# A change to a kernel

A Trainium2 kernel in Tile. Each change is traced through the code before it is run; then its result is given, and at the end why.

## The inputs

From the reference program:

~~~python
D_MODEL = 1024
BATCH = 1
SEQ = 256
DEPTH = 1
GRID_W = 64
CTX_LEN = 256
NORM_EPS = 1e-6
N_MOD = 6
NA_HEADS = 16
NA_HEAD_DIM = 64
NA_WIDTH = NA_HEADS * NA_HEAD_DIM
NA_KH = 8
NA_KW = 16
ROPE_BASE = 10000.0
SSD_WIDTH = 2 * D_MODEL
SSD_HEAD_DIM = 64
SSD_HEADS = SSD_WIDTH // SSD_HEAD_DIM
SSD_GROUPS = 4
SSD_STATE = 128
SSD_CONV = 5
SSD_CHUNK = 128
SSD_XBC = SSD_WIDTH + 2 * SSD_GROUPS * SSD_STATE
N_EXPERTS = 16
EXPERT_FF = 2048
EC_CAPACITY_FACTOR = 2
IN_COLS = 3 * NA_WIDTH + SSD_WIDTH + SSD_XBC + 2 * SSD_HEADS + 2 * D_MODEL
DEPTH_2 = 2
HEAD_DIM = 64
A_HEADS = 4
A_VDIM = 2 * HEAD_DIM
B_HEADS = 8
B_BRANCHES = ((128, 1), (512, 4), (2048, 16))
B_BLOCK = 128
C_HEADS = 16
C_Q_RANK = 384
C_KV_RANK = 256
C_NOPE = 64
C_ROPE = 32
C_VDIM = 64
C_SCALE = (C_NOPE + C_ROPE) ** -0.5
IDX_HEADS = 8
IDX_DIM = 64
IDX_ROPE = 32
TOPK_MAX = 256
Q_BLOCK = 128
D_FF = 4 * D_MODEL
PLE_DIM = 256
ROPE_THETA = 10000.0
EPS = 1e-6
N_EVEN = (DEPTH_2 + 1) // 2
F32 = jnp.float32
def setup_inputs(seed=0):
    out = dict(first_inputs(seed))
    for name, value in second_inputs(seed + 1).items():
        if name != "x":
            out[name + "_2"] = value
    return out
def setup_inputs(seed=0):
    import zlib
    import numpy as np
    out = dict(_drawn_inputs(seed))
    spreads = {}
    factors = {'norm_post_ffn': 3.268,
     'na_rpb': 7.136,
     'ssd_d_skip': 4.442,
     'g_cq_2': 2.743,
     'g_ckv_2': 5.435}
    for name, (base, spread) in spreads.items():
        noise = np.random.default_rng([zlib.crc32(name.encode()), seed]).standard_normal(out[name].shape)
        drawn = base * np.exp(spread * noise) if base else spread * noise
        out[name] = jnp.asarray(drawn.astype(out[name].dtype))
    for name, factor in factors.items():
        out[name] = (out[name] * factor).astype(out[name].dtype)
    return out
~~~

## The kernel

This version passes the check below. Parts that the changes do not touch are left out, as marked.

~~~python
import math
from contextlib import ExitStack
import numpy as np
import concourse.bass as bass
import concourse.tile as tile
from concourse import mybir
from concourse._compat import with_exitstack
F32 = mybir.dt.float32
F32R = mybir.dt.float32r
AF = mybir.ActivationFunctionType
OP = mybir.AluOpType
AX = mybir.AxisListType
PSUM = bass.MemoryType.PSUM
NEG = -1e30
class Streams:
    class Item:
        pass
    def __init__(self):
        self.now, self.live = 0.0, []
    def add(self, gen, rank):
        it = self.Item()
        it.gen, it.rank, it.wake, it.cond, it.done = gen, rank, self.now, None, False
        self.live.append(it)
        return it
# ... lines 25 to 47 left out
class Weights:
    class Piece:
        pass
    def __init__(self, nc, st, pool, raws, cuts, lat=3.5, pool_every=0):
        self.nc, self.st, self.pool, self.raws, self.cuts, self.lat = nc, st, pool, raws, cuts, lat
        self.blocks, self.order, self.loaded, self.cut, self.live = [], [], 0, 0, 0
        self.pool_every, self.raw_pool = pool_every, pool
    def plan(self, W, r0, kt, c0, n, uses=2, g=4, s=2, raw=False):
        parts = []
        for q in range(0, kt, g):
            k = min(g, kt - q)
            b = len(self.blocks)
            self.blocks.append([W[r0 + q * 128:r0 + (q + k) * 128, c0:c0 + n].rearrange("(k p) n -> p k n", p=128), k, n, None])
            for i in range(0, k, s):
                pc = self.Piece()
                pc.block, pc.s, pc.kk, pc.left, pc.hi, pc.raw = b, i, min(s, k - i), uses, None, raw
                pc.idx = len(self.order)
                self.order.append(pc)
                parts.append((q + i, pc.kk, pc))
        return parts
    def load(self):
        while self.loaded < min(self.order[self.cut].block + self.raws, len(self.blocks)):
            blk = self.blocks[self.loaded]
            raw = self.raw_pool.tile([128, 2048], F32, name=f"wraw{self.loaded}", tag="wraw", bufs=self.raws)
            blk[3] = raw[:, :blk[1] * blk[2]].rearrange("p (k n) -> p k n", k=blk[1])
            self.nc.sync.dma_start(blk[3], blk[0])
            self.loaded += 1
    def pump(self):
        nc = self.nc
        while self.cut < len(self.order) and self.live < self.cuts:
# ... lines 78 to 85 left out
            hi, lo = (self.pool.tile([128, 1024], F32R, name=f"w{p}{self.cut}", tag="w" + p, bufs=self.cuts) for p in "hl")
# ... lines 87 to 93 left out
            self.live += 1
    def get(self, pc):
        yield lambda: self.has(pc)
        if pc.ready > self.st.now:
            yield pc.ready - self.st.now
    def has(self, pc):
        self.pump()
        return pc.hi is not None
    def use(self, pc):
        pc.left -= 1
        if not pc.left and not pc.raw:
            self.live -= 1
            self.pump()
P = dict(swq=1, side=(1, 3), d1a=2, raws1=3, cuts1=4, d2a=25, dl=20, lowu=1, pe1=0, raws2=2, cuts2=3, ering=15, eringx=2, ekeep=1, raws=3, cuts=5, pe3=0, d4=16, d2=12, d1=4, depth=3,
# ... lines 108 to 110 left out
def tile_kernel(ctx: ExitStack, tc: tile.TileContext, A, out, dbg=None):
# ... lines 112 to 114 left out
    def nm(s):
        uid[0] += 1
        return f"{s}_{uid[0]}"
    def dump(key, ap, dst=None):
        if key in dbg:
            nc.gpsimd.dma_start(dbg[key] if dst is None else dst(dbg[key]), ap)
    def phase(name, es, side=None):
        return es.enter_context(tc.tile_pool(name=name, bufs=1, side=side, reuse_waits="tile"))
    cst = phase("cst", ctx)
    st = Streams()
    ready = set()
    cx = {}
    L = {}
    def has(*keys):
        return lambda: all(k in ready for k in keys)
    def psum_phase(es, **banks):
        cx["psum"] = es.enter_context(tc.tile_pool(name="psum", bufs=1, space=PSUM, reuse_waits="tile"))
        cx["banks"] = banks
    def heap_phase(name, es, side=None, **bufs):
        cx["heap"] = phase(name, es, side)
        cx["bufs"] = bufs
    def bank(tag, *shape):
        return cx["psum"].tile([128] + list(shape or (512,)), F32, name=nm(tag), tag=tag, bufs=cx["banks"][tag])
    def buf(kb, shape, dt=F32):
        return cx["heap"].tile([128] + list(shape), dt, name=nm(f"d{kb}"), tag=f"d{kb}", bufs=cx["bufs"][f"d{kb}"])
    def pair(kb, kt, n=128):
        return tuple(buf(kb, (kt, n), F32R) for _ in range(2))
    def low(shape, dt=F32):
        return cx["low"].tile([128] + list(shape), dt, name=nm("dl"), tag="dl", bufs=P["dl"])
    def low_pair():
        return tuple(low((4, 128), F32R) for _ in range(2))
    def tagged(tag, shape, bufs, dt=F32):
        return cx["heap"].tile([128] + list(shape), dt, name=nm(tag), tag=tag, bufs=bufs)
    def col(n=1, bufs=16):
        return cst.tile([128, n], F32, name=nm("col"), tag=f"col{n}", bufs=bufs)
    pin = tc.keep_in_program_order
    def late(*a):
        return pin(dma(*a))
    dma = nc.gpsimd.dma_start if P["swq"] else nc.scalar.dma_start
    tri = cst.tile([128, 6, 128], F32, name="tri")
    nc.scalar.dma_start(tri, A["tri"])
    ident, m_gt, m_lt, m_le, m_ge, ones = (tri[:, i, :] for i in range(6))
    nhalf = cst.tile([128, 1], F32, name="nhalf")
    nc.gpsimd.memset(nhalf, -0.5)
    eps1024 = cst.tile([128, 1], F32, name="eps1024")
    nc.gpsimd.memset(eps1024, 1024e-6)
    def mm(out, lhsT, rhs, start, stop, rate=1.7e-3):
        nc.tensor.matmul(out, lhsT, rhs, start=start, stop=stop)
        st.now += rate * rhs.free_size()
    def tr(out, in_):
        nc.tensor.transpose(out, in_, ident)
        st.now += 0.11
    def mm3(ps, ah, al, bh, bl, first, last):
        nc.tensor.matmul(ps, ah, bh, start=first, stop=False)
        nc.tensor.matmul(ps, ah, bl, start=False, stop=False)
        nc.tensor.matmul(ps, al, bh, start=False, stop=last)
        st.now += 3 * max(0.213, 0.422e-3 * bh.free_size())
    def put(hi, lo, src):
        nc.scalar.activation(hi, src, AF.Copy)
        nc.vector.tensor_tensor(lo, src, hi.bitcast(F32), op=OP.subtract)
    def pool_tt(out, a, b, op):
        nc.gpsimd.tensor_tensor(out, a, b, op=op)
    def silu(dst, x, tmp):
        nc.scalar.activation(tmp, x, AF.Tanh, scale=0.5)
        nc.vector.scalar_tensor_tensor(tmp, tmp, 1.0, x, op0=OP.add, op1=OP.mult)
        nc.vector.tensor_scalar(dst, tmp, 0.5, None, op0=OP.mult)
    def sq_sum(src, n, dst):
        nc.scalar.activation(cst.tile([128, 1024], F32, name=nm("junk"), tag="junk", bufs=1)[:, 0:n], src, AF.Square, accum_out=dst)
    def rstd(src, n):
        ss, t, r = col(), col(), col()
        sq_sum(src, n, ss)
        nc.vector.tensor_scalar(t, ss, 1.0 / n, 1e-6, op0=OP.mult, op1=OP.add)
        nc.gpsimd.tensor_tensor(r, t, nhalf, op=OP.pow)
        return r
    def rstd32(halves):
        ss, s, q = col(2), col(), col()
        for c, y in enumerate(halves):
            sq_sum(y, 512, ss[:, c:c + 1])
        yield 1.5
        nc.vector.scalar_tensor_tensor(s, ss[:, 0:1], ss[:, 1:2], eps1024, op0=OP.add, op1=OP.add)
        nc.gpsimd.tensor_tensor(q, s, nhalf, op=OP.pow)
        yield 0.6
        return q
    def resid(dst, halves, grow, tmp=None):
        q = yield from rstd32(halves)
        for c, y in enumerate(halves):
            cols = slice(c * 512, c * 512 + 512)
            d = tmp() if tmp else tagged("rt", (512,), 2)
            nc.vector.scalar_tensor_tensor(d, y, q, grow[:, cols], op0=OP.mult, op1=OP.mult)
            nc.vector.tensor_tensor(dst[:, cols], dst[:, cols], d, op=OP.add)
            yield 1.6
    def row(pool, src, n, name, **kw):
        t = pool.tile([128, n], F32, name=name, **kw)
        late(t, bass.AP(tensor=src.tensor, offset=src.offset, ap=[[0, 128], [1, n]]))
        return t
    def lin(sp, kt0, n, parts, ps, first=True, last=True, wait=None):
        wts = cx["wts"]
        for i, (q, kk, pc) in enumerate(parts):
            yield from wts.get(pc)
            if wait:
                yield has(*[wait(q + j) for j in range(kk)])
            for j in range(kk):
                mm3(ps[:, :n], sp[0][:, kt0 + q + j, :], sp[1][:, kt0 + q + j, :], pc.hi[:, j, :], pc.lo[:, j, :],
                    first and i + j == 0, last and i == len(parts) - 1 and j == kk - 1)
            wts.use(pc)
            yield 0
    def plan(W, r0, KT, c0, ncols, n=512, **kw):
        return [cx["wts"].plan(W, r0, KT, c0 + c, min(n, ncols - c), **kw) for c in range(0, ncols, n)]
    def several(gens, depth, key, rank):
        active = []
        for g in gens:
            yield lambda: sum(not a.done for a in active) < depth
            active.append(st.add(g, rank))
        yield lambda: all(a.done for a in active)
        ready.add(key)
    res = phase("res", ctx)
    x1 = [res.tile([128, 1024], F32, name=f"x1_{t}") for t in range(2)]
    early = ExitStack()
    cx["wts"] = Weights(nc, st, phase("w1", early), P["raws1"], P["cuts1"], pool_every=P["pe1"])
    cx["low"] = phase("low", early)
    psum_phase(early, L=4, tp=2, S=2)
    heap_phase("h1", early, d2=P["d2a"], d1=P["d1a"])
    pre = phase("pre", early)
    cx["wts"].raw_pool = phase("w1r", early)
    W = A["w_in"]
    XBC0, DT0, GATE0 = 5120, 8192, 8256
    def plan_T(c0, ncols):
        return plan(W, 0, 8, c0, ncols, 256, uses=1, g=8, s=4)
    def plan_nat(c0, ncols, uses):
        return plan(W, 0, 8, c0, ncols, uses=uses)
    def plan_ada(blk):
        L["ada", blk] = plan(A["w_ada"], 0, 8, blk * 512, 512, uses=1, g=4, s=4, raw=True)[0]
    for blk in (2, 0, 3, 1):
        plan_ada(blk)
    L["dt"] = plan_T(DT0, 128)
    L["B"] = plan_T(XBC0 + 2048, 512)
    L["C"] = plan_T(XBC0 + 2560, 512)
    def plan_xs(g):
        L["xs", g] = plan_T(XBC0 + g * 512, 512)
    def plan_z(g):
        L["z", g] = plan_nat(3072 + g * 512, 512, 1)[0]
        plan_ada(4 + 2 * g)
        plan_ada(5 + 2 * g)
    def plan_br(g):
        L["br", g] = plan(A["w_br_ssd"], g * 512, 4, 0, 1024, uses=1)
    ORDER = ["xs0", "xs1", "z0", "br0", "xs2", "z1", "br1", "xs3", "z2", "br2", "gate2", "z3", "br3"]
    for what in ORDER:
        if what == "gate2":
            L["gate2"] = plan_nat(GATE0 + 1024, 1024, 1)
        else:
            dict(xs=plan_xs, z=plan_z, br=plan_br)[what[:-1]](int(what[-1]))
    for hf in range(2):
        for i, x in enumerate("qkv"):
            L[x, hf] = plan_nat(i * 1024 + hf * 512, 512, 1)[0]
    L["gate1"] = plan_nat(GATE0, 1024, 2)
    for hf in range(2):
        L["br_na", hf] = plan(A["w_br_na"], hf * 512, 4, 0, 1024)
    L["w_out"] = plan(A["w_out"], 0, 8, 0, 1024)
    cc = pre.tile([128, 8, 2], F32, name="cc")
    nc.scalar.dma_start(cc, A["cc"])
    cz = pre.tile([128, 8, 32], F32, name="cz")
    nc.gpsimd.memset(cz, 0.0)
    silu(cz[:, :, 0:2], cc, pre.tile([128, 8, 2], F32, name="cct"))
    bada = res.tile([128, 48], F32, name="bada")
    nc.scalar.dma_start(bada, A["b_ada_cols"])
    mod = res.tile([128, 48, 2], F32, name="mod")
    gpre = res.tile([128, 2, 8], F32, name="gpre")
    nc.scalar.dma_start(gpre, A["n_pre_cols"])
    gs2, rrow = res.tile([128, 8], F32, name="gs2"), res.tile([128, 16], F32, name="rrow")
    wr, wrs = (cx["low"].tile([128, 8, 16], F32, name=x) for x in ("wr", "wrs"))
    nc.scalar.dma_start(wr, A["w_router"].rearrange("(k p) n -> p k n", p=128))
    aff = res.tile([128, 2, 16], F32, name="aff")
    rx = [res.tile([128, 1], F32, name=f"rx{t}") for t in range(2)]
    iota = res.tile([128, 32], F32, name="iota")
    nc.scalar.dma_start(iota, A["iota"])
    hT = tuple(pre.tile([128, 8, 512], F32R, name="hT" + x) for x in "hl")
    def ada(blk):
        ps = bank("L")
        for g, (_, _, pc) in enumerate(L["ada", blk]):
            yield from cx["wts"].get(pc)
            for j in range(4):
                mm(ps[32 * j:32 * j + 32, :], cz[:, 4 * g + j, :], pc.hi[:, j, :], g == 0, g == 1, 0.46e-3)
            cx["wts"].use(pc)
            yield 0
        def tail():
            arow = buf(2, (512,))
            nc.vector.tensor_copy(arow, ps)
            yield 1.2
            tp = bank("tp", 4, 128)
            for b in range(4):
                tr(tp[:, b, :], arow[:, b * 128:(b + 1) * 128])
            m = mod[:, 4 * blk:4 * blk + 4, :]
            nc.vector.tensor_reduce(m, tp.rearrange("p b (j i) -> p b i j", j=4)[:, :, 0:2, :], axis=AX.X, op=OP.add)
            nc.vector.tensor_tensor(m, m, bada[:, 4 * blk:4 * blk + 4, None].to_broadcast([128, 4, 2]), op=OP.add)
            yield 0.6
            ready.add(("mod", blk))
        st.add(tail(), 0)
    xh = []
    def load_x():
        for t in range(4):
            x = [buf(2, (512,)) for _ in range(2)]
            for c in range(2):
                nc.scalar.dma_start(x[c], A["x" if t < 2 else "ctx"][(t % 2) * 128:(t % 2 + 1) * 128, c * 512:(c + 1) * 512])
            q = yield from rstd32(x)
            for c in range(2):
                nc.vector.tensor_scalar(x[c], x[c], q, 32.0, op0=OP.mult, op1=OP.mult)
            xh.append(x)
        yield 1.0
        ready.add("xh")
    def make_h():
        gs1 = pre.tile([128, 8, 2], F32, name="gs1")
        yield has("xh")
        for hf in range(2):
            yield has(("mod", 2 + hf), ("mod", hf))
            ks = slice(4 * hf, 4 * hf + 4)
            nc.vector.scalar_tensor_tensor(gs1[:, ks, :], mod[:, 8 + 4 * hf:12 + 4 * hf, :], 1.0,
                                           gpre[:, 0, ks, None].to_broadcast([128, 4, 2]), op0=OP.add, op1=OP.mult)
            for kt in range(4 * hf, 4 * hf + 4):
                tp = bank("tp", 4, 128)
                for t in range(4):
                    tr(tp[:, t, :], xh[t][hf][:, (kt % 4) * 128:(kt % 4 + 1) * 128])
                hf_ = buf(2, (512,))
                tv = tp.rearrange("p t n -> p (t n)")
                nc.scalar.activation(hf_[:, 0:256], tv[:, 0:256], AF.Identity, scale=gs1[:, kt, 0:1], bias=mod[:, kt, 0:1])
                nc.vector.tensor_scalar(hf_[:, 256:512], tv[:, 256:512], gs1[:, kt, 1:2], mod[:, kt, 1:2],
                                        op0=OP.mult, op1=OP.add)
                put(hT[0][:, kt, :], hT[1][:, kt, :], hf_)
                dump("hT", hf_, lambda d: d[:, kt, :])
                yield 0.9
                ready.add(("h", kt))
    cw = pre.tile([128, 24, 6], F32, name="cw")
    nc.scalar.dma_start(cw, A["conv_cols"])
    dsk = row(pre, A["ssd_d_skip"][0], 32, "dsk")
    dtc = pre.tile([128, 2, 64], F32, name="dtc")
    nc.scalar.dma_start(dtc, A["dt_rows"])
    rp = pre.tile([128, 2, 4, 32], F32, name="rp")
    nc.scalar.dma_start(rp, A["rope2d"])
    dt = pre.tile([128, 4, 64], F32, name="dt")
    a = pre.tile([128, 4, 64], F32, name="a")
    ex = pre.tile([128, 12, 32], F32, name="ex")
    nc.vector.tensor_scalar(cw, cw, 0.5, None, op0=OP.mult)
    sel = pre.tile([128, 12], F32, name="sel")
    nc.scalar.dma_start(sel, A["sel"])
    identr = pre.tile([128, 128], F32R, name="identr")
    nc.scalar.activation(identr, ident, AF.Copy)
    never = pre.tile([128, 2, 128], F32R, name="never")
    nc.scalar.activation(never, tri[:, 1:3, :], AF.Copy, scale=NEG)
    R, V = [], []
    def lin_T(key, T, evac, wait=None):
        for c, parts in enumerate(L[key]):
            n = parts[0][2].hi.shape[2] if parts[0][2].hi is not None else (128 if key == "dt" else 256)
            for b in range(n // 128):
                ps = bank("L")
                for i, (q, kk, pc) in enumerate(parts):
                    yield from cx["wts"].get(pc)
                    for j in range(kk):
                        if wait:
                            yield has(wait(q + j))
                        cols = slice(b * 128, b * 128 + 128)
                        mm3(ps[:, :T], pc.hi[:, j, cols], pc.lo[:, j, cols], hT[0][:, q + j, :T], hT[1][:, q + j, :T],
                            i + j == 0, i == len(parts) - 1 and j == kk - 1)
                    if b == n // 128 - 1:
                        cx["wts"].use(pc)
                    yield 0
                st.add(evac(2 * c + b, ps), 0)
    def lin_nat(key, sp, toks, evac, chunks=None):
        for c, parts in enumerate(L[key] if chunks is None else [L[key]]):
            pss = [bank("L") for _ in toks]
            for i, (q, kk, pc) in enumerate(parts):
                yield from cx["wts"].get(pc)
                for ti, t in enumerate(toks):
                    for j in range(kk):
                        x = sp(t)
                        mm3(pss[ti], x[0][:, q + j, :], x[1][:, q + j, :], pc.hi[:, j, :], pc.lo[:, j, :],
                            i + j == 0, i == len(parts) - 1 and j == kk - 1)
                    if i == len(parts) - 1:
                        st.add(evac(ti, c, pss[ti]), 0)
                    yield 0
                cx["wts"].use(pc)
    def h_tok(t):
        return tuple(x[:, :, t * 128:(t + 1) * 128] for x in hT)
    def ev_dt(b, ps):
        dtT = buf(2, (512,))
        nc.scalar.activation(dtT, ps, AF.Copy)
        yield 1.2
        tp = bank("tp", 4, 128)
        for t in range(4):
# ... lines 402 to 408 left out
        expA = pre.tile([128, 64], F32, name="expA")
# ... lines 410 to 422 left out
        nc.vector.tensor_scalar(dtx, dtx, 0.0, None, op0=OP.max)
        nc.vector.scalar_tensor_tensor(dt, dtq, 2.0, dtx, op0=OP.mult, op1=OP.add)
        nc.vector.scalar_tensor_tensor(a, dt, -1.0, expA[:, None, :].to_broadcast([128, 4, 64]), op0=OP.mult, op1=OP.mult)
        dump("dt", dt)
        yield 3.0
        cs = bank("tp", 12, 32)
        F, Bw = slice(0, 32), slice(32, 64)
        jobs = [[(m_le, 0, F)], [(m_ge, 0, Bw)], [(m_le, 1, F)], [(m_ge, 1, Bw)], [(m_gt, 0, F)], [(m_lt, 1, Bw)],
                [(m_gt, 2, F), (ones, 3, F)], [(m_gt, 3, F)], [(m_lt, 2, Bw)], [(m_lt, 3, Bw), (ones, 2, Bw)],
                [(ones, 0, F)], [(ones, 1, Bw)]]
        for i, job in enumerate(jobs):
            for k, (m, t, hs) in enumerate(job):
                mm(cs[:, i, :], m, a[:, t, hs], k == 0, k == len(job) - 1, 7e-3)
        nc.scalar.activation(ex, cs, AF.Exp)
        yield 1.0
        for i, t, hs in ((4, 0, F), (5, 1, Bw), (6, 2, F), (7, 3, F), (8, 2, Bw), (9, 3, Bw)):
            nc.vector.tensor_tensor(ex[:, i, :], ex[:, i, :], dt[:, t, hs], op=OP.mult)
        tot = bank("tp", 4, 128)
        for i in range(4):
            c, d = divmod(i, 2)
            for j in range(4):
                mm(tot[32 * j:32 * j + 32, i, :], a[:, c, d * 32:(d + 1) * 32], (m_le, m_ge)[d], True, True, 0.6e-3)
        hi, lo = buf(2, (4, 128), F32R), buf(2, (4, 128), F32R)
        put(hi, lo, tot)
        V.append(low( (4, 128)))
        nc.gpsimd.memset(V[0][0:64], 1.0)
        yield 1.5
        for rows, x in ((slice(64, 96), hi), (slice(96, 128), lo)):
            nc.vector.tensor_scalar(V[0][rows], x[rows].bitcast(F32), -1.0, None, op0=OP.mult)
        for i in range(4):
            r = low((4, 128), F32R)
            for rows, x in ((slice(0, 32), hi), (slice(32, 64), lo)):
                nc.vector.tensor_tensor(r[rows], sel[rows, 0:4, None].to_broadcast([32, 4, 128]),
                                        x[rows, i, None, :].bitcast(F32).to_broadcast([32, 4, 128]), op=OP.mult)
# ... lines 457 to 460 left out
    def conv(ps, ch, T, dst=None):
# ... lines 462 to 483 left out
        yield P["lat_silu"]
        dst = acc[:, :T] if dst is None else dst
        nc.vector.scalar_tensor_tensor(dst, th[:, :T], 1.0, acc[:, :T], op0=OP.add, op1=OP.mult)
        yield 1.0
        return dst
    Bn = [low((512,)) for _ in range(4)]
    BT = [low((4, 128)) for _ in range(2)]
    CT = [low((4, 128)) for _ in range(2)]
    xs = {}
    def ev_tok(ch, b, ps, dst, extra=None):
        o = yield from conv(ps, ch, 512)
        if extra:
            extra(o)
        tp = bank("tp", 4, 128)
        for t in range(4):
            tr(tp[:, t, :], o[:, t * 128:(t + 1) * 128])
        for t in range(4):
            nc.scalar.activation(dst[t][:, b * 128:(b + 1) * 128], tp[:, t, :], AF.Copy)
        yield 1.0
    def ev_B(b, ps):
        def keep(o):
            for c in range(2):
                nc.gpsimd.tensor_copy(BT[c][:, b, :], o[:, c * 128:(c + 1) * 128])
        yield from ev_tok(16 + b, b, ps, Bn, keep)
        ready.add(("B", b))
    def ev_C(b, ps):
        o = yield from conv(ps, 20 + b, 256)
        for c in range(2):
            nc.gpsimd.tensor_copy(CT[c][:, b, :], o[:, c * 128:(c + 1) * 128])
        yield 0.8
        ready.add(("C", b))
    def h8(x):
        return x.rearrange("p (h d) -> p h d", h=8)
    def ssd(g):
        yield has("ex", ("B", g), ("C", g), *(("xs", g, b) for b in range(4)))
        x = xs[g]
        hs = slice(g * 8, g * 8 + 8)
        hsb = slice(32 + g * 8, 32 + g * 8 + 8)
        gn = slice(g * 128, (g + 1) * 128)
        def scaled(t, w, pool):
            o = buf(2, (512,))
            wb = w[:, :, None].to_broadcast([128, 8, 64])
            if pool:
                pool_tt(h8(o), h8(x[t]), wb, OP.mult)
            else:
                nc.vector.tensor_tensor(h8(o), h8(x[t]), wb, op=OP.mult)
            return o
        H = {}
# ... lines 532 to 547 left out
        def chunk(c):
# ... lines 549 to 560 left out
            for hf in range(2):
                E = []
# ... lines 563 to 594 left out
            nc.vector.tensor_tensor(y, y, yd.rearrange("p b n -> p (b n)"), op=OP.add)
            dump("ssd", y, lambda d: d[c, :, g * 512:(g + 1) * 512])
            ys[g, c] = y
            yield 0.8
            ready.add(("y", g, c))
        yield from several([chunk(c) for c in range(2)], P["sdepth"], ("ssd", g), 1)
    ys, uT = {}, {}
    def ev_z(g):
        def ev(ti, _, ps):
# ... lines 604 to 607 left out
            dma(ssn, A["ssd_norm"][0:1, g * 512:(g + 1) * 512].partition_broadcast(128))
            yield has(("y", g, ti))
            u = ys.pop((g, ti))
            nc.vector.scalar_tensor_tensor(u, sz, 0.5, u, op0=OP.mult, op1=OP.mult)
# ... lines 612 to 617 left out
            for b in range(4):
                tr(tp[:, b, :], u[:, b * 128:(b + 1) * 128])
            uT[g, ti] = low_pair() if P["lowu"] else pair(2, 4)
            put(*uT[g, ti], tp)
            yield 1.5
            ready.add(("uT", g, ti))
        return ev
    def ev_br(g):
        def ev(ti, c, ps):
            o = x1[ti][:, c * 512:(c + 1) * 512]
            if g == 0:
                nc.scalar.activation(o, ps, AF.Copy)
            else:
                nc.vector.tensor_tensor(o, o, ps, op=OP.add)
            ready.add(("um", g, ti, c))
            yield 0.1
        return ev
    sg2 = {}
    def ev_gate2(ti, c, ps):
        sg2[ti, c] = buf(2, (512,))
        nc.scalar.activation(sg2[ti, c], ps, AF.Tanh, scale=0.5)
        yield has(("um", 3, ti, c))
        o = x1[ti][:, c * 512:(c + 1) * 512]
        nc.vector.scalar_tensor_tensor(o, sg2[ti, c], 1.0, o, op0=OP.add, op1=OP.mult)
        if c:
            dump("ussd", x1[ti], lambda d: d[ti])
    qz, kT, vn, oT = {}, {}, {}, {}
    def rope2d(dst, ps, ti, base):
        v, d = (x.rearrange("p (h a f i) -> p h a f i", h=8, a=2, f=2) for x in (ps, dst))
        cos, sin = (rp[:, ti, b, :].rearrange("p (a i) -> p a i", a=2)[:, None].to_broadcast([128, 8, 2, 16])
                    for b in (base, base + 1))
        mv = buf(2, (512,)).rearrange("p (f h a i) -> p f h a i", f=2, h=8, a=2)
        for f in range(2):
            nc.vector.tensor_tensor(d[:, :, :, f, :], v[:, :, :, f, :], cos, op=OP.mult)
            nc.vector.tensor_tensor(mv[:, f], v[:, :, :, 1 - f, :], sin, op=OP.mult)
        nc.gpsimd.tensor_tensor(d[:, :, :, 0, :], d[:, :, :, 0, :], mv[:, 0], op=OP.subtract)
        nc.gpsimd.tensor_tensor(d[:, :, :, 1, :], d[:, :, :, 1, :], mv[:, 1], op=OP.add)
    def ev_qk(kind, hf):
        def ev(ti, _, ps):
            n = buf(2, (512,))
            if ti < 2:
                rope2d(n, ps, ti, 2 * kind)
                yield P["lat_rope"]
            else:
                nc.scalar.activation(n, ps, AF.Copy)
                yield 1.2
# ... lines 664 to 666 left out
            if kind:
                kT[hf, ti] = buf(2, (4, 128))
                nc.scalar.activation(kT[hf, ti], tp, AF.Copy)
            else:
                for s in range(2):
                    q = qz[hf, ti, s] = buf(2, (4, 128))
# ... lines 673 to 677 left out
    def ev_v(hf):
        def ev(ti, _, ps):
            vn[hf, ti] = buf(2, (512,))
            nc.scalar.activation(vn[hf, ti], ps, AF.Copy)
            yield 1.0
            ready.add(("v", hf, ti))
        return ev
    def na_pair(hf, pr, t):
        bt = [buf(2, (512,)) for _ in range(2)]
        for s in range(2):
            o = 128 - 128 * t
            dma(bt[s][:, 0:256], A["na_bias"][hf * 8 + 2 * pr + s][:, o:o + 256])
            nc.gpsimd.memset(bt[s][:, 256:512], 0.0)
        yield has(("q", hf, t), *((x, hf, b) for x in "kv" for b in range(4)))
        Ss, mx = [], col(8)
        for s in range(2):
            ps = bank("S")
            for b in range(4):
                mm(ps[:, b * 128:(b + 1) * 128], qz[hf, t, s][:, pr, :], kT[hf, b][:, pr, :], True, True)
            S = buf(2, (512,))
            nc.vector.tensor_tensor_reduce(out=S, in0=ps, in1=bt[s], op0=OP.add, op1=OP.max, scale=1.0,
                                           scalar=-3e38, accum_out=mx[:, s:s + 1])
            Ss.append(S)
            yield 0.5
        nc.vector.tensor_scalar(mx[:, 2:4], mx[:, 0:2], -1.0, None, op0=OP.mult)
        yield P["lat_sm"]
        for s in range(2):
            nc.scalar.activation(Ss[s], Ss[s], AF.Exp, bias=mx[:, 2 + s:3 + s], accum_out=mx[:, 4 + s:5 + s])
        yield P["lat_exp"] + 0.3
        nc.vector.reciprocal(mx[:, 6:8], mx[:, 4:6])
        for s in range(2):
            nc.vector.tensor_scalar(Ss[s], Ss[s], mx[:, 6 + s:7 + s], None, op0=OP.mult)
        yield P["lat_nrm"]
        pT = []
        for s in range(2):
            tp = bank("tp", 4, 128)
            for b in range(4):
                tr(tp[:, b, :], Ss[s][:, b * 128:(b + 1) * 128])
            p = buf(2, (4, 128))
            if s:
                nc.vector.tensor_copy(p, tp)
            else:
                nc.scalar.activation(p, tp, AF.Copy)
            pT.append(p)
        yield P["lat_tp"]
        po = bank("tp", 128)
        for b in range(4):
            for s in range(2):
                c0 = (2 * pr + s) * 64
                mm(po[s * 64:(s + 1) * 64, :], vn[hf, b][:, c0:c0 + 64], pT[s][:, b, :], b == 0, b == 3, 0.9e-3)
        put(oT[hf, t][0][:, pr, :], oT[hf, t][1][:, pr, :], po)
        yield 0.8
    def attend(hf):
        for t in range(2):
            oT[hf, t] = low_pair()
        yield from several([na_pair(hf, pr, t) for pr in range(4) for t in range(2)], P["ndepth"], ("na", hf), 1)
    def main():
        for blk in (2, 0, 3, 1):
            yield from ada(blk)
        if dbg.get("stop") == "h":
            return
        wait = lambda k: ("h", k)
        yield from lin_T("dt", 512, ev_dt, wait)
        yield from lin_T("B", 512, ev_B)
        yield from lin_T("C", 256, ev_C)
        st.add(ssds(), 1)
        for what in ORDER:
            if what == "gate2":
                yield from lin_nat("gate2", h_tok, [0, 1], ev_gate2)
                continue
            kind, g = what[:-1], int(what[-1])
            if kind == "xs":
                if g > 1:
                    yield has(("ssd", g - 2))
                xs[g] = [buf(2, (512,)) for _ in range(4)]
                def ev(b, ps, g=g):
                    yield from ev_tok(g * 4 + b, b, ps, xs[g])
                    ready.add(("xs", g, b))
                yield from lin_T(("xs", g), 512, ev)
            elif kind == "z":
                yield from lin_nat(("z", g), h_tok, [0, 1], ev_z(g), 1)
                yield from ada(4 + 2 * g)
                yield from ada(5 + 2 * g)
            else:
                yield has(("uT", g, 0), ("uT", g, 1))
                yield from lin_nat(("br", g), lambda t, g=g: uT[g, t], [0, 1], ev_br(g))
        if dbg.get("stop") == "ssd":
            return
        for hf in range(2):
            yield from lin_nat(("q", hf), h_tok, [0, 1], ev_qk(0, hf), 1)
            yield from lin_nat(("k", hf), h_tok, range(4), ev_qk(1, hf), 1)
            yield from lin_nat(("v", hf), h_tok, range(4), ev_v(hf), 1)
            if hf == 0:
                st.add(attend_all(), 1)
        st.add(router_rows(), 1.5)
        for t in range(2):
            st.add(merge(t), 2 + t)
    def ssds():
        for g in range(4):
            yield from ssd(g)
    def attend_all():
        for hf in range(2):
            yield from attend(hf)
    def merge(t):
# ... lines 782 to 788 left out
        for hf in range(2):
            yield has(("na", hf))
            for c in range(2):
                yield from lin(oT[hf, t], 0, 512, L["br_na", hf][c], acc[c], hf == 0, hf == 1)
        for c in range(2):
            o = x1[t][:, c * 512:(c + 1) * 512]
            nc.vector.scalar_tensor_tensor(sg[c], sg[c], 1.0, acc[c], op0=OP.add, op1=OP.mult)
            pool_tt(o, o, sg[c], OP.add)
        dump("umix", x1[t], lambda d: d[t])
        if dbg.get("stop") != "attn":
            yield from mix(t)
    grow1, xt = [], {}
    def mod_row(dst, chunk, tag, tmp):
        for hf in range(2):
            dg = tmp()
            for b in range(4):
                k = chunk * 8 + hf * 4 + b
                nc.vector.tensor_scalar(dg[:, b, :], ident, mod[:, k, 0:1], None, op0=OP.mult)
            pb = bank(tag)
            mm(pb, ones, dg.rearrange("p b n -> p (b n)"), True, True)
            nc.vector.tensor_tensor(dst[hf], dst[hf], pb, op=OP.mult)
    def router_rows():
        yield has(*[("mod", b) for b in range(12)])
        for t in range(2):
            for c in range(2):
# ... lines 814 to 822 left out
        nc.vector.tensor_tensor(wr, wr, gs2[:, :, None].to_broadcast([128, 8, 16]), op=OP.mult)
        mod_row(grow1, 2, "S", lambda: low((4, 128)))
        yield 0.5
        ps = bank("S", 16)
        for kt in range(8):
            mm(ps, ones, wrs[:, kt, :], kt == 0, kt == 7)
        nc.vector.tensor_copy(rrow, ps)
    def mix(t):
        sp = [low_pair() for _ in range(2)]
        for c in range(2):
            tp = bank("tp", 4, 128)
            for b in range(4):
                tr(tp[:, b, :], x1[t][:, (4 * c + b) * 128:(4 * c + b + 1) * 128])
            hi, lo = sp[c]
            nc.scalar.activation(hi, tp, AF.Copy, scale=0.5)
            nc.vector.scalar_tensor_tensor(lo, tp, 0.5, hi.bitcast(F32), op0=OP.mult, op1=OP.subtract)
        yield 1.5
        acc = [bank("L") for _ in range(2)]
# ... lines 841 to 850 left out
        for c in range(2):
            cols = slice(c * 512, c * 512 + 512)
            d = low((512,))
            nc.vector.scalar_tensor_tensor(d, acc[c], q, grow1[c], op0=OP.mult, op1=OP.mult)
            nc.vector.tensor_tensor(x1[t][:, cols], xt[t, c], d, op=OP.add)
        x1T = []
        for c in range(2):
# ... lines 858 to 862 left out
            if c:
                nc.vector.tensor_copy(x1T[c], tp)
            else:
                nc.scalar.activation(x1T[c], tp, AF.Copy)
        for c in range(2):
            sq_sum(x1[t][:, c * 512:c * 512 + 512], 512, ss2[:, c:c + 1])
        dump("x1", x1[t], lambda d: d[t])
        yield 0.8
        for kt in range(8):
# ... lines 872 to 890 left out
    early.close()
    if dbg.get("stop") in ("h", "ssd", "attn", "mix"):
        return
    def plan_mlp(i):
        for f in range(9):
            if f < 8:
                L["in", i, f] = plan(A["w_mlp_in"][i], 0, 8, f * 512, 512)[0]
            if f:
                L["out", i, f - 1] = plan(A["w_mlp_out"][i], (f - 1) * 512, 4, 0, 1024)
        L["gate", i] = plan(A["w_ple_gate"][i], 0, 8, 0, 1024)
# ... lines 901 to 918 left out
    def load_c(name, shape):
        t = pc.tile([128, *shape], F32, name="c_" + name)
        late(t, A[name])
        return t
    def gain_row(gain):
        g = pc.tile([128, 1024], F32, name=nm("g"), tag="g", bufs=2)
        late(g, bass.AP(tensor=gain.tensor, offset=gain.offset, ap=[[0, 128], [1, 1024]]))
        return g
    def ple_load(i):
        ppT[i] = [pc.tile([128, 2, 256], dt, name=nm("pp" + x), tag="pp" + x, bufs=1)
                  for x, dt in (("h", F32R), ("l", F32R), ("t", F32))]
        late(ppT[i][2], A["p_T"][i].rearrange("(k p) n -> p k n", p=128))
    def ple_split(i):
        put(*ppT[i])
    heap_phase("me", me, "right")
    NE, NX = P["ering"], P["eringx"]
    slots = []
# ... lines 936 to 939 left out
    def load_e(ap, k, n):
        i = cx["nload"]
        cx["nload"] += 1
        s = i if i < NE + NX else (i - NX - NE) % NE
        t = slots[s][0].tile([128, k, n], F32, name=nm("ew"), tag="ew")
        nc.sync.dma_start(t if k > 1 else t[:, 0, :], ap)
        return t
    def drop_slots(n):
        while len(slots) > n:
            slots.pop()[1].close()
    xg = cx["heap"].tile([128, 8, 512], F32, name="xg")
    oh = cx["heap"].tile([128, 2, 16, 32], F32, name="oh")
# ... lines 952 to 961 left out
    tp = bank("tp", 2, 128)
    for t in range(2):
        tr(tp[0:16, t, :], aff[:, t, :])
    work, sel_, code = (rp_.tile([128, 256], F32, name=x)[0:16] for x in ("tkw", "tksel", "code"))
    m8 = rp_.tile([128, 8], F32, name="m8")[0:16]
    src = tp[0:16].rearrange("p t n -> p (t n)")
    for _ in range(4):
# ... lines 969 to 974 left out
    tp = bank("tp", 2, 16)
    for t in range(2):
        nc.tensor.transpose(tp[:, t, :], code[:, t * 128:(t + 1) * 128], ident[0:16, 0:16])
    codeT = rp_.tile([128, 2, 16], F32, name="codeT")
    nc.vector.tensor_copy(codeT, tp)
    ohr = rp_.tile([128, 2, 16, 32], F32R, name="ohr")
# ... lines 981 to 985 left out
    def load_ed(e, kc):
        return load_e(A["w_ed"][e, kc * 256:(kc + 1) * 256, :].rearrange("(k p) n -> p k n", p=128), 2, 1024)
    def gather(kt):
        ps = bank("tp")
        for i in range(4):
            t, p = divmod(i, 2)
            nc.tensor.matmul(ps, xcut[t, kt // 4][p][:, kt % 4 * 128:kt % 4 * 128 + 128], ohr[:, t].rearrange("p e s -> p (e s)"),
                             start=i == 0, stop=i == 3)
        if kt % 2:
            nc.vector.tensor_scalar(xg[:, kt, :], ps, gs2[:, kt:kt + 1], mod[:, 24 + kt, 0:1], op0=OP.mult, op1=OP.add)
        else:
            nc.scalar.activation(xg[:, kt, :], ps, AF.Identity, scale=gs2[:, kt:kt + 1], bias=mod[:, 24 + kt, 0:1])
    for kt in range(2):
        gather(kt)
    for e in range(16):
# ... lines 1001 to 1022 left out
        if e == 5:
            lam = pc.tile([128, 8], F32, name="lam")
# ... lines 1025 to 1041 left out
        tp = bank("tp", 4, 128)
# ... lines 1043 to 1052 left out
        G = tagged("G", (2, 128), 2)
# ... lines 1054 to 1126 left out
        ps = bank("S", 2, 256)
# ... lines 1128 to 1135 left out
        tp = bank("tp", 2, t + 1, 128)
# ... lines 1137 to 1149 left out
    def ple_proj(t, i):
        pe[i, t] = buf(4, (1024,))
        sp = tuple(x[:, :, t * 128:(t + 1) * 128] for x in ppT[i])
        for c in range(2):
            ps = bank("S")
            yield from lin(sp, 0, 512, L["ple", i][c], ps)
            nc.vector.tensor_copy(pe[i, t][:, c * 512:(c + 1) * 512], ps)
    def out_proj(t, sp, groups, gain, key):
        acc = [bank("X") for _ in range(2)]
        if key not in gains:
            gains[key] = gain_row(gain)
            nc.gpsimd.tensor_scalar(gains[key], gains[key], 32.0, None, op0=OP.mult)
        for g, (k, kt0, pcs) in enumerate(groups):
            yield has(k)
            for c in range(2):
                yield from lin(sp, kt0, 512, pcs[c], acc[c], g == 0, g == len(groups) - 1)
        yield from resid(h[t], acc, gains[key])
        dump(key, h[t], lambda d: d[t])
    def relu_T(t, ps, r, key):
        m = buf(2, (512,))
        nc.scalar.activation(m, ps, AF.Relu, scale=r)
# ... lines 1171 to 1173 left out
        tp = bank("tp", 4, 128)
# ... lines 1175 to 1221 left out
    def zero_q():
        q = buf(4, (4, 2, 128))
        for s in range(2):
            nc.gpsimd.memset(q[(1 - s) * 64:(2 - s) * 64, :, s, :], 0.0)
        return q
# ... lines 1227 to 1239 left out
        tp = bank("tp", 4, 128)
# ... lines 1241 to 1250 left out
    def rope2(dst, src, nh, half, cos, sin):
        cb, sb = (x[:, None, :].to_broadcast([128, nh, half]) for x in (cos, sin))
        a_, b_ = src[:, :, 0:half], src[:, :, half:2 * half]
        mv = buf(2, (512,))[:, :2 * nh * half].rearrange("p (f h i) -> p f h i", f=2, h=nh)
        nc.vector.tensor_tensor(mv[:, 0], b_, sb, op=OP.mult)
        nc.vector.tensor_tensor(mv[:, 1], a_, sb, op=OP.mult)
        nc.vector.tensor_tensor(dst[:, :, 0:half], a_, cb, op=OP.mult)
        nc.vector.tensor_tensor(dst[:, :, half:2 * half], b_, cb, op=OP.mult)
        nc.gpsimd.tensor_tensor(dst[:, :, 0:half], dst[:, :, 0:half], mv[:, 0], op=OP.subtract)
        nc.gpsimd.tensor_tensor(dst[:, :, half:2 * half], dst[:, :, half:2 * half], mv[:, 1], op=OP.add)
# ... lines 1261 to 1263 left out
        ps = bank("S", 2, 256)
# ... lines 1265 to 1274 left out
        tp = bank("tp", t + 1, 128)
# ... lines 1276 to 1287 left out
    def mixer_ab(t):
        hn, r = yield from pre_T(t, 0)
        rpr = bp.tile([128, 4, 32], F32, name=nm("rpr"), tag="rpr", bufs=2)
# ... lines 1291 to 1305 left out
        def diff():
            yield from several([diff_head(t, hd, ao) for hd in range(4)], P["depth"], ("A0", t), 0.5)
            tp = bank("tp", 4, 128)
            for b in range(4):
                tr(tp[:, b, :], ao[:, b * 128:(b + 1) * 128])
            put(sp[0][:, 0:4, :], sp[1][:, 0:4, :], tp)
            yield 1.5
            ready.add(("A", t))
# ... lines 1314 to 1317 left out
    CS = 96 ** -0.5
    def c16(t, i):
        return rp16[:, t, i, :]
    def heads_T(x, dst, keys):
        yield P["lat_rope"]
        tp = bank("tp", 4, 128)
        for j in range(4):
            tr(tp[0:96, j, :], x[:, j, :])
        nc.scalar.activation(dst[0:96], tp[0:96], AF.Copy)
        yield 1.2
        ready.add(keys)
# ... lines 1329 to 1334 left out
        tp = bank("tp", 4, 128)
# ... lines 1336 to 1341 left out
    def index(t, qiz, wi):
        nk = 128 * (t + 1)
        sc = bp.tile([128, 256], F32, name=nm("isc"), tag="isc", bufs=2)[:, :nk]
# ... lines 1345 to 1358 left out
        for _ in range(8):
# ... lines 1360 to 1368 left out
    def mixer_c(t):
        hn, rr = yield from pre_T(t, 2)
        pc = buf(4, (744,))
# ... lines 1372 to 1379 left out
        krn = bp.tile([128, 32], F32, name=nm("krn"), tag="krn", bufs=2)
        wi = bp.tile([128, 8], F32, name=nm("wi"), tag="wi", bufs=2)
        ps_n = []
        for (c0, n, k0, sp), r in zip(jobs, rs):
# ... lines 1384 to 1395 left out
        for (c0, n, k0, sp), o in zip(jobs, ps_n):
# ... lines 1397 to 1404 left out
        tp = bank("tp", 128)
        tr(tp, kd)
        kiT[t] = bp.tile([128, 128], F32, name=nm("kiT"), tag="kiT", bufs=2)
# ... lines 1408 to 1411 left out
        ps = bank("X")
# ... lines 1413 to 1444 left out
        def keys(pr):
            g = pr // 2
            return [("cq", g, t), ("mask", t)] + [("ck", g, b) for b in range(t + 1)] + [("cv", b) for b in range(t + 1)]
        st.add(several([head_pair(t, lambda s, pr=pr: qT[pr // 4][:, (2 * pr + s) % 8, :],
                                  lambda b, s, pr=pr: kT[b][pr // 4][:, (2 * pr + s) % 8, :],
                                  lambda b, s, pr=pr: vc[b][:, (2 * pr + s) * 64:(2 * pr + s + 1) * 64],
                                  smask[t], sp, pr, keys(pr)) for pr in range(8)], P["depth"], ("C", t), 0.5), 0.4)
        yield from out_proj(t, sp, [(("C", t), 0, L["c_out"])], A["g_mix_post"][1], "c")
    def block(t):
        yield from mixer_ab(t)
        yield from mlp_ple(t, 0)
        if dbg.get("stop") == "l0":
            return
        yield from mixer_c(t)
        yield from mlp_ple(t, 1)
# ... lines 1460 to 1465 left out
_OUTS = [((256, 1024), "float32")]
F = np.float32
def _tri():
    p, f = np.arange(128)[:, None], np.arange(128)[None, :]
    return np.stack([p == f, p > f, p < f, p <= f, p >= f, p >= 0 * f], axis=1).astype(F)
def _angles(n, half):
    inv = (10000.0 ** (-np.arange(half, dtype=F) / F(half))).astype(F)
    return n.astype(F)[:, None] * inv[None, :]
def _rope_tables(ang, scale):
    c, s = np.cos(ang).astype(F), np.sin(ang).astype(F)
    t = np.stack([c * F(scale), s * F(scale), c, s], axis=1)
    return np.ascontiguousarray(t.reshape(2, 128, 4, -1).transpose(1, 0, 2, 3))
def _masks():
    i, j = np.arange(256)[:, None], np.arange(256)[None, :]
    causal = i >= j
    d = i - j
    m = (causal & (d <= 128)).astype(int) + (causal & (d % 4 == 0)) + (causal & (d % 16 == 0))
    t = np.stack([np.where(causal, 0.0, NEG), np.where(m > 0, np.log(np.maximum(m, 1)), NEG)]).astype(F)
    return np.ascontiguousarray(t.reshape(2, 2, 128, 256).transpose(2, 0, 1, 3))
def _na_bias(rpb):
    r2, qc = np.divmod(np.arange(128), 64)
    kr, kc = np.divmod(np.arange(384), 64)
    dr = np.clip(kr[None, :] - 2 - r2[:, None] + 7, 0, 14)
    dc = np.clip(kc[None, :] - qc[:, None] + 15, 0, 30)
    start = np.clip(qc - 8, 0, 48)[:, None]
    ok = (kc[None, :] >= start) & (kc[None, :] < start + 16)
    return np.where(ok[None], rpb[:, dr, dc], F(NEG))
def _cols(v):
    return np.ascontiguousarray(v.reshape(-1, 128).T)
def layout(I):
    g = {k: np.asarray(v) for k, v in I.items()}
    pos = np.arange(256)
    D = {}
# ... lines 1499 to 1538 left out
def kernel(**inputs):
# ... lines 1540 to 1542 left out
    arrays, A = {}, {}
    for name, arr in layout(inputs).items():
        arrays[f"in_{name}_dram"] = arr
        A[name] = nc.dram_tensor(f"in_{name}_dram", arr.shape, mybir.dt.from_np(arr.dtype), kind="ExternalInput").ap()
    shape, dtype = _OUTS[0]
    out = nc.dram_tensor("out_0_dram", shape, mybir.dt.from_np(np.dtype(dtype)), kind="ExternalOutput").ap()
# ... lines 1549 to 1553 left out
~~~

## The check

Each version is built for the chip and then run in the instruction-level simulator with its race detector on. The run must end, and the outputs must be finite and agree with the reference within bounds. A version can fail by a data race, a semaphore race, a deadlock, NaN or inf, wrong values, a read of memory that it has not written, or a refusal by the build. The simulator fills memory that was never written with NaN and refuses most reads of bytes that still belong to an earlier tile. Tile gives a tile its slot at its first write; tiles of one tag take their slots in the order in which the code first writes them, while other ready work may be reordered; a deadlock over slots is found when the kernel is built.

## Change 1, to the kernel above

~~~diff
--- before.py
+++ after.py
@@ -244,11 +244,15 @@
         return plan(W, 0, 8, c0, ncols, uses=uses)
     def plan_ada(blk):
         L["ada", blk] = plan(A["w_ada"], 0, 8, blk * 512, 512, uses=1, g=4, s=4, raw=True)[0]
-    for blk in (2, 0, 3, 1):
-        plan_ada(blk)
+    def plan_half(k, c0, ncols):
+        return plan(W, 512 * k, 4, c0, ncols, uses=1, g=4, s=1024 // ncols)[0]
+    for k in range(2):
+        plan_ada(2 + k)
+        plan_ada(k)
+        L["B", k] = plan_half(k, XBC0 + 2048, 512)
+        L["C", k] = plan_half(k, XBC0 + 2560, 256)
     L["dt"] = plan_T(DT0, 128)
-    L["B"] = plan_T(XBC0 + 2048, 512)
-    L["C"] = plan_T(XBC0 + 2560, 512)
+    L["C"] = plan_T(XBC0 + 2816, 256)
     def plan_xs(g):
         L["xs", g] = plan_T(XBC0 + g * 512, 512)
     def plan_z(g):
@@ -288,8 +292,8 @@
     iota = res.tile([128, 32], F32, name="iota")
     nc.scalar.dma_start(iota, A["iota"])
     hT = tuple(pre.tile([128, 8, 512], F32R, name="hT" + x) for x in "hl")
-    def ada(blk):
-        ps = bank("L")
+    def ada(blk, tag="L"):
+        ps = bank(tag)
         for g, (_, _, pc) in enumerate(L["ada", blk]):
             yield from cx["wts"].get(pc)
             for j in range(4):
@@ -310,11 +314,13 @@
             ready.add(("mod", blk))
         st.add(tail(), 0)
     xh = []
+    xin = [[buf(2, (512,)) for _ in range(2)] for _ in range(4)]
+    for t in range(4):
+        for c in range(2):
+            nc.sync.dma_start(xin[t][c], A["x" if t < 2 else "ctx"][(t % 2) * 128:(t % 2 + 1) * 128, c * 512:(c + 1) * 512])
     def load_x():
         for t in range(4):
-            x = [buf(2, (512,)) for _ in range(2)]
-            for c in range(2):
-                nc.scalar.dma_start(x[c], A["x" if t < 2 else "ctx"][(t % 2) * 128:(t % 2 + 1) * 128, c * 512:(c + 1) * 512])
+            x = xin[t]
             q = yield from rstd32(x)
             for c in range(2):
                 nc.vector.tensor_scalar(x[c], x[c], q, 32.0, op0=OP.mult, op1=OP.mult)
@@ -377,6 +383,19 @@
                         cx["wts"].use(pc)
                     yield 0
                 st.add(evac(2 * c + b, ps), 0)
+    def lin_half(k, key, pss, T, evac):
+        for q, kk, pc in L[key]:
+            yield from cx["wts"].get(pc)
+            for b, ps in enumerate(pss):
+                for j in range(kk):
+                    kt = 4 * k + q + j
+                    yield has(("h", kt))
+                    cols = slice(b * 128, b * 128 + 128)
+                    mm3(ps[:, :T], pc.hi[:, j, cols], pc.lo[:, j, cols], hT[0][:, kt, :T], hT[1][:, kt, :T], kt == 0, kt == 7)
+                if kt == 7:
+                    st.add(evac(b, ps), 0)
+            cx["wts"].use(pc)
+            yield 0
     def lin_nat(key, sp, toks, evac, chunks=None):
         for c, parts in enumerate(L[key] if chunks is None else [L[key]]):
             pss = [bank("L") for _ in toks]
@@ -732,14 +751,16 @@
             oT[hf, t] = low_pair()
         yield from several([na_pair(hf, pr, t) for pr in range(4) for t in range(2)], P["ndepth"], ("na", hf), 1)
     def main():
-        for blk in (2, 0, 3, 1):
-            yield from ada(blk)
+        bB, bC = [bank("L") for _ in range(4)], [bank("S") for _ in range(2)]
+        for k in range(2):
+            yield from ada(2 + k, "tp")
+            yield from ada(k, "tp")
+            yield from lin_half(k, ("B", k), bB, 512, ev_B)
+            yield from lin_half(k, ("C", k), bC, 256, ev_C)
         if dbg.get("stop") == "h":
             return
-        wait = lambda k: ("h", k)
-        yield from lin_T("dt", 512, ev_dt, wait)
-        yield from lin_T("B", 512, ev_B)
-        yield from lin_T("C", 256, ev_C)
+        yield from lin_T("dt", 512, ev_dt)
+        yield from lin_T("C", 256, lambda b, ps: ev_C(2 + b, ps))
         st.add(ssds(), 1)
         for what in ORDER:
             if what == "gate2":
~~~

### Trace

1. The hunks in order.
   - Plan: `L["B", k]` (512 rows, 512 columns) and `L["C", k]` (512 rows, 256 columns) are interleaved with the ada blocks as 2, 0, B0, C0, 3, 1, B1, C1. Then come `dt` and a 256-column `L["C"]` at XBC0+2816. Pool tags `wraw`, `wh` and `wl` are touched.
   - `ada` takes a bank tag.
   - Eight x/ctx tiles of tag `d2` are loaded on `nc.sync` ahead of the streams, and `load_x` uses `xin[t]`.
   - `lin_half` is new. It accumulates k-halves into given banks.
   - `main` holds four `L` banks and two `S` banks, runs ada on `tp`, and reorders dt and C.

2. Shapes of the plan. `plan_half(k, c0, ncols)` calls `plan(W, 512*k, 4, c0, ncols, g=4, s=1024//ncols)`, whose default n is 512, so exactly one chunk comes back and `[0]` is its parts list.
   - B: one block with k=4, n=512 fills raw 4*512 = 2048 exactly. s=2 gives pieces of 2*512 = 1024, the size of the `wh`/`wl` tile.
   - C: raw 4*256 = 1024, and one piece with s=4 of 4*256 = 1024.
   - Rows are 0..511 for k=0 and 512..1023 for k=1. All fit.

3. Columns and keys. Old C covered XBC0+2560..3071. The new halves cover 2560..2815 and `L["C"]` covers 2816..3071. `lin_T("C", 256, lambda b, ps: ev_C(2 + b, ps))` has one chunk, c=0, so b is 0, 1 and the calls are `ev_C(2)` and `ev_C(3)`. `lin_half` calls `ev_C(0)` and `ev_C(1)`. Each of `("C", 0..3)` is made ready once, which is what `ssd` waits for. B gives b = 0..3 from `enumerate(pss)` over four banks.

4. Weight order against use. `Weights` cuts in planned order, and consumption must match. `main` runs ada 2, ada 0, B0, C0, ada 3, ada 1, B1, C1, dt, C, then ORDER, which matches the plan. Every new piece has `uses=1`, and `lin_half` calls `cx["wts"].use(pc)` once per piece, after all banks have used it.

5. Accumulation, by hand.
   - k=0, first B piece q=0, kk=2: for b=0, kt=0 starts (`kt == 0`) and kt=1 adds; likewise b=1..3 in their own banks.
   - k=0, second piece: kt=2, 3.
   - k=1, last piece q=2: kt=6, 7, with `kt == 7` on the final matmul of `mm3`; then `st.add(evac(b, ps), 0)`.
   
   Could a start in between clear an open sum? The Trainium skill's PSUM page says a first matmul clears bits over its own bank and the quadrants written. The six open groups sit in six banks, and ada and the transposes go to the two `tp` banks. No clearing reaches an open group.

6. PSUM slots. `psum_phase(early, L=4, tp=2, S=2)` is eight banks. bB takes all of `L` and bC all of `S` until their evacuations. Does anything need `L` or `S` before that? ada now uses `tp`; `ssds()` is added only afterwards; `lin_T("dt")` comes after both halves. dt's first `L` bank waits for `conv` to read bB[0]. That reading needs bB's finished matmuls, all issued earlier, and no result of dt. The inside of `conv` is left out.

7. `tp` with ada on it. Can both slots be held by open sums while a transpose needs one?
   - k=0: ada(2) holds one slot and its tail's `tensor_copy(arow, ps)` frees it. ada(0) may open the other. The tail's own `tp` takes a freed slot and is read at once by the `tensor_reduce`. `make_h` cannot use `tp` before `("mod", 2), ("mod", 0)`.
   - k=1: ada(3) starts only after `lin_half(0, ...)`, which yields `has(("h", kt))` for kt 0..3. By then all four `make_h` transposes of half 0 and their readers are issued. Half 1 waits for mod 3 and mod 1.
   
   The ada sums and `make_h` therefore never compete for `tp`. In ada, rows 32j..32j+31 lie in separate quadrants of the `tp` bank, as they did in `L`.

8. Stream dependencies as a cycle question. `make_h` half 0 needs mod 2 and 0, columns 8..11 and 0..3 of `mod`, written by those tails. It needs no B result. `lin_half(0)` needs h 0..3; ada 3 and 1 need only weights and `cz`; half 1 then runs. No cycle among the generators. dt dropped its `wait`, but `lin_half(1, ...)` has already waited for h 4..7 and `lin_half(0, ...)` for h 0..3, so the hT writers are issued before dt's matmuls.

9. Raw ring, raws1=3, cuts1=4. Blocks: ada2 = 0, 1; ada0 = 2, 3; B0 = 4; C0 = 5; ada3 = 6, 7; ada1 = 8, 9; B1 = 10; C1 = 11. If raw pieces do not count in `live`, a pump may emit the cut of the first B1 piece early (B0 two, C0 one, B1 the fourth). Its block 10 needs a slot of `wraw`, likely that of block 7, freed by ada(3)'s matmuls, which the code emits after B0's matmuls, which need hT from ScalarE and VectorE work emitted later. Is that a deadlock? Only if the unready cut held its queue ahead of that work.
   - Within `wraw`, first writes stay in order: block 7 follows block 4, whose readers are B0's cuts; block 9 follows block 6, and so on.
   - None of the hT work writes `wraw`, `wh` or `wl`, so as ready work it may go ahead of the blocked cut, and the chain resolves.
   
   The middle of `pump` is left out. This is the riskiest point of timing, but the printed lines close no cycle.

10. `xin`. Eight `d2` tiles out of 25 are first written by sync DMAs before any pump load, so they take free slots. Each `x[c]` is read by `sq_sum` inside `rstd32` after its own DMA, with Tile's wait. Source slices and shapes are unchanged. `xh` keeps the same tiles, last read by `make_h`.

11. Evacuation burst. Up to four `ev_B` and two `ev_C` overlap. Their visible `d2` needs stay small beside 25, and the eight x tiles are finished by then, since all h are ready. `low` demand is the same set of tiles (Bn, BT, CT, V, r). In `ev_tok`, each `tp` is written and read without a yield between.

12. Operand legality. `mm3` receives F32R slices of `pc.hi`/`pc.lo` and hT as in `lin_T`, with N=512 or 256 within one bank. `cols` reaches 512 for B and 256 for C, inside the pieces.

13. Weighing. No fault is established. The riskiest new access is bB held open across ada and `make_h`. It is closed by `ada(2 + k, "tp")`, which keeps other groups out of `L`, and by `yield has(("h", kt))`, which orders the hT reads. The raw-ring look-ahead leaves some deadlock risk. The forecast is that the version passes.

Verdict before the run: it passes the check (chance of passing: 77 in 100).

### Result

The version passed the check.

## Why change 1 passed

A near version deadlocked:

~~~text
DeadlockException: Deadlock detected!
Tile L_57_412 (needed by I-413, InstMatmult from kernel.py::162) is waiting for a slot of tag 'L' of pool 'psum' (bufs=4); all of that tag's slots are held by L_22_162, L_23_163, L_24_164, L_25_165.
Tile wraw9_199 (needed by I-200, InstDMACopy from kernel.py::73) is waiting for a slot of tag 'wraw' of pool 'w1r' (bufs=3); all of that tag's slots are held by wraw6_181, wraw7_191, wraw8_197.
If the tiles on a line above must be live at the same time, raise bufs= for their tag or give some of them another tag.
  line 1570, in kernel: with tile.TileContext(nc) as tc:
~~~

From that version to this one:

~~~diff
--- before.py
+++ after.py
@@ -293,6 +293,6 @@
     nc.scalar.dma_start(iota, A["iota"])
     hT = tuple(pre.tile([128, 8, 512], F32R, name="hT" + x) for x in "hl")
-    def ada(blk):
-        ps = bank("L")
+    def ada(blk, tag="L"):
+        ps = bank(tag)
         for g, (_, _, pc) in enumerate(L["ada", blk]):
             yield from cx["wts"].get(pc)
@@ -754,6 +754,6 @@
         bB, bC = [bank("L") for _ in range(4)], [bank("S") for _ in range(2)]
         for k in range(2):
-            yield from ada(2 + k)
-            yield from ada(k)
+            yield from ada(2 + k, "tp")
+            yield from ada(k, "tp")
             yield from lin_half(k, ("B", k), bB, 512, ev_B)
             yield from lin_half(k, ("C", k), bC, 256, ev_C)
~~~

The risky place is the second trip of `main`. The four tiles of `bB` fill all `L` slots with sums left open until kt 7. Closing them needs `("h", 4)` to `("h", 7)`, which `make_h` gives only after `("mod", 3)` and `("mod", 1)`, and those come from `ada(3)` and `ada(1)`. If ada drew from `L`, its first matmul would need a slot that is released only after the later matmuls into `bB`.

The near version's message shows this: `L_57_412`, needed by matmul I-413, waits for tag `L` (bufs=4), held by `L_22_162` to `L_25_165`. These are likely the bank of `ada(3)` and the four of `bB`. The first trip escapes because slots are given at first write, and both ada sums are written before `bB`. The `wraw9` line fits as a consequence: blocks 6 to 8 belong to adas that cannot be computed, so their raw tiles stay held.

`ps = bank(tag)` with `ada(2 + k, "tp")` and `ada(k, "tp")` breaks the circle. Each tail copies its sum out of `tp`, and `yield has(("h", kt))` keeps `ada(3)` behind the half-0 transposes. The deciding rule is Tile's slot rule, applied to the code and confirmed by the message.

The trace in hindsight. The forecast was right. Step 7 decided it, with step 6: six open sums fill `L` and `S`, and ada on `tp` competes with neither them nor `make_h`. Step 13 named the same line, `ada(2 + k, "tp")`. Step 9 rested on the left-out part of `pump`, and step 11's small `d2` demand on the left-out `conv`. The pass settles both for this build: no slot cycle arises in `wraw` or `d2`. Step 8's absence of a cycle among the generators is also settled. What the sums do on a chip is not run.

To carry over. When accumulations are held open across other work, list what their remaining matmuls wait for, and check that none of that work first writes a tile of the same PSUM tag while all its slots are held. Count from first writes, not from `bank()` calls: in the near version the first trip was safe and the second was not.
